# A change to a kernel

A Trainium2 kernel in raw Bass. Each change is traced through the code before it is run; then its result is given, and at the end why.

## The inputs

From the reference program:

~~~python
D_MODEL = 2048
BATCH = 1
SEQ = 256
DEPTH = 1
CHUNK = 64
HEAD_DIM = 64
N_HEADS_A = 16
N_KV_A = 4
GROUP_A = N_HEADS_A // N_KV_A
WINDOW = 128
WINDOW_CHUNKS = WINDOW // CHUNK
N_HEADS_B = 16
IDX_HEADS = 16
IDX_DIM = 64
TOPK = 256
QBLOCK = 128
NUM_BUCKETS = 32
MAX_DISTANCE = 128
FFN_DIM = 5504
EPS = 1e-6
Q_A_W = N_HEADS_A * HEAD_DIM
KV_A_W = N_KV_A * HEAD_DIM
Q_B_W = N_HEADS_B * HEAD_DIM
KV_B_W = HEAD_DIM
QI_W = IDX_HEADS * IDX_DIM
KI_W = IDX_DIM
WI_W = IDX_HEADS
IN_SIZES = (Q_A_W, KV_A_W, KV_A_W, Q_B_W, KV_B_W, KV_B_W, QI_W, KI_W, WI_W, D_MODEL, D_MODEL)
IN_COLS = sum(IN_SIZES)
SPLIT_POINTS = tuple(int(v) for v in np.cumsum(IN_SIZES)[:-1])
kernel_name = "hybrid_swa_sink_dsa_macaron_block"
_drawn_inputs = setup_inputs
def setup_inputs(seed: int = 0) -> dict:
    key = jax.random.key(seed)
    ks = jax.random.split(key, 24)
    f32 = jnp.float32
    def w(k, shape, fan_in):
        return jax.random.normal(k, shape, f32) * (fan_in ** -0.5)
    def gain(k, shape):
        return 1.0 + 0.1 * jax.random.normal(k, shape, f32)
    L = DEPTH
    return {
        "x": jax.random.normal(ks[0], (BATCH, SEQ, D_MODEL), f32),
        "norm_ffn1": gain(ks[1], (L, D_MODEL)),
        "w1_ffn1": w(ks[2], (L, D_MODEL, FFN_DIM), D_MODEL),
        "w3_ffn1": w(ks[3], (L, D_MODEL, FFN_DIM), D_MODEL),
        "w2_ffn1": w(ks[4], (L, FFN_DIM, D_MODEL), FFN_DIM),
        "norm_mix": gain(ks[5], (L, D_MODEL)),
        "w_in": w(ks[6], (L, D_MODEL, IN_COLS), D_MODEL),
        "q_norm_a": gain(ks[7], (L, HEAD_DIM)),
        "k_norm_a": gain(ks[8], (L, HEAD_DIM)),
        "sinks_a": 0.5 * jax.random.normal(ks[9], (L, N_HEADS_A), f32),
        "q_norm_b": gain(ks[10], (L, HEAD_DIM)),
        "k_norm_b": gain(ks[11], (L, HEAD_DIM)),
        "rel_bias": 0.5 * jax.random.normal(ks[12], (NUM_BUCKETS, N_HEADS_A + N_HEADS_B), f32),
        "w_branch_a": w(ks[13], (L, Q_A_W, D_MODEL), Q_A_W),
        "w_branch_b": w(ks[14], (L, Q_B_W, D_MODEL), Q_B_W),
        "w_out": w(ks[15], (L, D_MODEL, D_MODEL), D_MODEL),
        "norm_ffn2": gain(ks[16], (L, D_MODEL)),
        "w1_ffn2": w(ks[17], (L, D_MODEL, FFN_DIM), D_MODEL),
        "w3_ffn2": w(ks[18], (L, D_MODEL, FFN_DIM), D_MODEL),
        "w2_ffn2": w(ks[19], (L, FFN_DIM, D_MODEL), FFN_DIM),
    }
def setup_inputs(seed=0):
    import zlib
    import numpy as np
    out = dict(_drawn_inputs(seed))
    spreads = {}
    factors = {'q_norm_a': 6.531, 'k_norm_a': 7.277, 'sinks_a': 8.0, 'q_norm_b': 4.942, 'k_norm_b': 5.361}
    for name, (base, spread) in spreads.items():
        noise = np.random.default_rng([zlib.crc32(name.encode()), seed]).standard_normal(out[name].shape)
        drawn = base * np.exp(spread * noise) if base else spread * noise
        out[name] = __import__('jax').numpy.asarray(drawn.astype(out[name].dtype))
    for name, factor in factors.items():
        out[name] = (out[name] * factor).astype(out[name].dtype)
    return out
~~~

## The kernel

This version passes the check below. Parts that the changes do not touch are left out, as marked.

~~~python
import concourse.bass as bass
from concourse import mybir
from contextlib import ExitStack
def macaron_block(nc, t, out):
    f32 = mybir.dt.float32
    f32r = mybir.dt.float32r
    ALU = mybir.AluOpType
    ACT = mybir.ActivationFunctionType
    AX = mybir.AxisListType
    P = 128
    S, D = t["x"].shape
    F = t["w1_ffn1"].shape[1]
    M = S // P
    N = 512
    KD = D // P
    KF = F // P
    XN = D // N
    FN = F // N
    TAIL = F - FN * N
    PAIR = 2
    RING = 4
    EPS = 1e-6
    HD = 64
    HEADS, KV, GROUP = 16, 4, 4
    IDX = 16
    TOPK = 64
    QA, KA, VA, QB, KB, VB, QI, KI, WI, GATES = 0, 1024, 1280, 1536, 2560, 2624, 2688, 3712, 3776, 3792
    HEAD_COLS = [KB, KB + 2 * N, KB + N]
    SHORT = GATES - HEAD_COLS[1]
    IN_CHUNKS = 8 + 2 * XN
    IN_UNITS = KD // PAIR
    MASKED = -1e30
    TAKEN = -3e38
    REL = 384
    JOBS = [("a", 0), ("a", 1), ("b", 0), ("b", 1)]
    FIRST_JOB = 3
    WARM_UP = 3
    FIRST_HEAD = 3
    PER_GATE_STEPS = 25
    UP_UNITS = 2 * KD // PAIR
    DOWN_UNITS = (KF + 1) // PAIR
    UP1 = 0
    DOWN1 = UP1 + (FN + 1) * UP_UNITS
    IN = DOWN1 + XN * DOWN_UNITS
    BRANCH = IN + IN_CHUNKS * IN_UNITS
    OUT = BRANCH + XN * IN_UNITS
    UP2 = OUT + XN * IN_UNITS
    DOWN2 = UP2 + (FN + 1) * UP_UNITS
    ALL_UNITS = DOWN2 + XN * DOWN_UNITS
    TURN_UP1 = XN - 1
    TURN_DOWN1 = TURN_UP1 + FN + 1
    TURN_IN = TURN_DOWN1 + XN
    TURN_BRANCH = TURN_IN + XN
    TURN_OUT = TURN_BRANCH + XN
    DIRECT = 3
    TURN_UP2 = TURN_OUT + XN
    TURN_DOWN2 = TURN_UP2 + FN + 1
    def in_pairs(w):
        return w.rearrange("(u k p) n -> u p k n", k=PAIR, p=P)
    with ExitStack() as ctx:
        def sb(name, shape, dt=f32):
            return ctx.enter_context(nc.sbuf_tensor(name, shape, dt))
        def pb(name, shape):
            return ctx.enter_context(nc.psum_tensor(name, shape, f32))
        def sem(name):
            return ctx.enter_context(nc.semaphore(name))
# ... lines 67 to 72 left out
        pending = sb("pending", [P, M, N])
        silu = sb("silu", [P, M, N])
        gain = sb("gain", [P, D])
        ident = sb("ident", [P, P])
# ... lines 77 to 95 left out
        den_all = sb("den_all", [P, GROUP])
        G_BYTES = (KF + 1) * S * 4
        MIXER = 2 * KD * S * 4
        TEMPS = MIXER + M * 2 * D * 4
        region = nc.sbuf_base
        arena = sb("arena", [P, (TEMPS + 25600) // 4])
        region = (region + 31) // 32 * 32
        def at(name, shape, offset, dt=f32):
            return nc.alloc_sbuf_tensor_at(name, shape, dt, offset=region + offset)
        g_high = at("g_high", [P, KF + 1, S], 0, f32r)
        g_low = at("g_low", [P, KF + 1, S], G_BYTES, f32r)
        proj = at("proj", [P, M, GATES], 0)
        m_high = at("m_high", [P, KD, S], 0, f32r)
        m_low = at("m_low", [P, KD, S], KD * S * 4, f32r)
        gates = at("gates", [P, M, 2 * D], MIXER)
        heads = at("heads", [P, M, 10, HD], TEMPS)
        qt_a = at("qt_a", [P, 2, S], TEMPS + 5120)
        qt_b = at("qt_b", [P, 2, S], TEMPS + 7168)
        kt_a = at("kt_a", [P, S], TEMPS + 9216)
        kt_b = at("kt_b", [P, S], TEMPS + 10240)
        kt_i = at("kt_i", [P, S], TEMPS + 11264)
        bias_a = at("bias_a", [P, GROUP, S], TEMPS + 12288)
        bias_b = at("bias_b", [P, GROUP, S], TEMPS + 16384)
        bias_b0 = at("bias_b0", [P, GROUP, P], TEMPS + 20480)
        score = at("score", [P, P + S], TEMPS + 22528)
        work = at("work", [P, P + S], TEMPS + 24064)
        onehot = at("onehot", [32, REL], 0)
        table = at("table", [32, 32], 2048)
        line = at("line", [32, REL], 4096)
        logits = pending[:].rearrange("p m n -> p (m n)")
        probs_t = silu[:].rearrange("p m n -> p (m n)")
        relu_sb = silu[:].rearrange("p m n -> p (m n)")[:, 0:2 * REL].rearrange("p (a n) -> p a n", a=2)
        head_squares = gain[:, 0:M * 10 * HD]
        qt_i = gain[:, 0:4 * S].rearrange("p (b n) -> p b n", b=4)
        bias_dram = nc.dram_tensor("bias_dram", (P, 2 * HEADS, S), f32, kind="Internal").ap()
        line_dram = nc.dram_tensor("line_dram", (32, REL), f32, kind="Internal").ap()
        pair_a = pb("pair_a", [P, M, N])
        pair_b = pb("pair_b", [P, M, N])
        turn = pb("turn", [P, N // P, S])
        att = pb("att", [P, M * N])
        turn_flat = turn[:].rearrange("p b n -> p (b n)")
        att_turn = att[:].rearrange("p (b n) -> p b n", b=N // P)
        raw_landed = [sem(f"raw_landed{i}") for i in range(RING)]
        high_ready = sem("high_ready")
        low_ready = sem("low_ready")
        units_done = sem("units_done")
        consts_in = sem("consts_in")
        ident_in = sem("ident_in")
        gain_in = sem("gain_in")
        first_gain_in = sem("first_gain_in")
        zeros_made = sem("zeros_made")
        x_in = [sem(f"x_in{i}") for i in range(XN)]
        x_ready = sem("x_ready")
        x_squared = sem("x_squared")
        small_done = sem("small_done")
        rstd_ready = sem("rstd_ready")
        silu_ready = sem("silu_ready")
        pending_ready = sem("pending_ready")
        turned = sem("turned")
        turned_high = sem("turned_high")
        turned_low = sem("turned_low")
        out_done = sem("out_done")
        settled = sem("settled")
        table_in = sem("table_in")
        line_made = sem("line_made")
        line_copied = sem("line_copied")
        line_saved = sem("line_saved")
        bias_saved = sem("bias_saved")
        columns_out = sem("columns_out")
        idx_staged = sem("idx_staged")
        idx_keys_normed = sem("idx_keys_normed")
        idx_keys_ready = sem("idx_keys_ready")
        idx_q_turned = sem("idx_q_turned")
        idx_q_ready = sem("idx_q_ready")
        idx_logits = sem("idx_logits")
        idx_relu = sem("idx_relu")
        idx_scored = sem("idx_scored")
        selected = sem("selected")
        bias_in_a = sem("bias_in_a")
        bias_in_b = sem("bias_in_b")
        bias_a_ready = sem("bias_a_ready")
        bias_b_ready = sem("bias_b_ready")
        copied = sem("copied")
        copied_b0 = sem("copied_b0")
        heads_staged = sem("heads_staged")
        heads_normed = sem("heads_normed")
        heads_turned = sem("heads_turned")
        qk_a_turned = sem("qk_a_turned")
        gains_ready = sem("gains_ready")
        qk_ready = sem("qk_ready")
        logits_made = sem("logits_made")
        logits_biased = sem("logits_biased")
        top_ready = sem("top_ready")
        probs_ready = sem("probs_ready")
        probs_turned = sem("probs_turned")
        probs_t_ready = sem("probs_t_ready")
        values_made = sem("values_made")
        y_ready = sem("y_ready")
        merged_a = sem("merged_a")
        block = ctx.enter_context(nc.Block())
        def place(base, c, per, u):
            return (base + u) % RING, c * (per // RING) + (base // RING + u // RING)
        def count(base, c, per, u):
            return c * per + (base + u + 1)
        @block.sync
        def _(sp):
            def load(view, col, cols, base, c, per, u, first=False):
                slot, _ = place(base, 0, per, u)
                behind = count(base, c, per, u) - RING
                if not isinstance(col, int):
                    col = sp.snap(col)
                if not isinstance(behind, int):
                    behind = sp.snap(behind)
                if not first:
                    sp.wait_ge(low_ready, behind)
                sp.dma_start(w_raw[:, slot, 0:view.shape[1], 0:cols],
                             view[:, :, bass.ds(col, cols)]).then_inc(raw_landed[slot], 16)
            def load_x(n):
                sp.dma_start(x_sb[:, :, n * N:(n + 1) * N],
                             t["x"].rearrange("(m p) d -> p m d", p=P)[:, :, n * N:(n + 1) * N]).then_inc(x_in[n], 16)
            def load_up(w1, w3, base, c, col, first=False):
                for u in range(UP_UNITS):
                    if first and u in (0, 2):
                        load_x(u // 2)
                    if first and u == RING:
                        load_x(2)
                        load_x(3)
                    w = in_pairs(w1 if u < UP_UNITS // 2 else w3)
                    load(w[u % (UP_UNITS // 2)], col, N, base, c, UP_UNITS, u, first and u < RING)
            def load_down(w2, base, n, col, half):
                for u in range(DOWN_UNITS):
                    k0 = u * PAIR * P
                    k1 = min(F, k0 + PAIR * P)
                    load(w2[k0:k1, :].rearrange("(k p) n -> p k n", p=P), col, N, base, n,
                         2 * DOWN_UNITS, half * DOWN_UNITS + u)
            def load_ffn(name, up, down, first):
                w1, w3, w2 = t["w1_" + name], t["w3_" + name], t["w2_" + name]
                load_up(w1, w3, up, 0, 0, first)
                with sp.Fori(1, FN) as c:
                    load_up(w1, w3, up, c, c * N)
                load_up(w1, w3, up, FN, F - N)
                with sp.Fori(0, XN // 2) as n:
                    for half in range(2):
                        load_down(w2, down, n, n * (2 * N) + half * N, half)
            def load_chunk(w, col, base, c, per, u0):
                for u in range(IN_UNITS):
                    load(w[u], col, N, base, c, per, u0 + u)
            load_ffn("ffn1", UP1, DOWN1, True)
            w_in = in_pairs(t["w_in"])
            for s in range(3):
# ... lines 246 to 261 left out
        def _(act):
            def weights_high(base, c, per, u, k=PAIR, first=False):
                slot, filled = place(base, c, per, u)
                act.wait_ge(raw_landed[slot], filled * 16 + 16)
                if not first:
                    act.wait_ge(units_done, count(base, c, per, u) - RING)
                nc.scalar.activation(w_high[:, slot, 0:k], w_raw[:, slot, 0:k], ACT.Copy).then_inc(high_ready, 1)
            def settle():
                act.sem_inc(settled, 1)
            def part_high(dst, number, src=turn):
                act.wait_ge(turned, number + 1)
                settle()
                nc.scalar.activation(dst, src[:], ACT.Copy).then_inc(turned_high, 1)
            def square(n, number):
                act.wait_ge(x_ready, number + 1)
                act.wait_ge(x_squared, XN + number)
                for m in range(M):
                    last = nc.scalar.activation(silu[:, m, :], x_sb[:, m, bass.ds(n * N, N)], ACT.Square,
                                                accum_out=ssq[:, m, bass.ds(n, 1)])
                last.then_inc(x_squared, 1)
            def silu_of_chunk(base, c, done, cols, turn0):
                act.wait_ge(units_done, count(base, c, UP_UNITS, UP_UNITS // 2 - 1))
                act.wait_ge(rstd_ready, done)
                act.wait_ge(pending_ready, c + turn0)
                for m in range(M):
                    last = nc.scalar.activation(silu[:, m, 0:cols], pair_a[:, m, 0:cols], ACT.Silu,
                                                scale=rstd[:, m:m + 1])
                last.then_inc(silu_ready, 1)
            def ffn(up, down, turn_up, turn_down, done, x0, direct, final):
                with act.Fori(0, FN) as c:
                    for b in range(2, UP_UNITS + 2):
                        weights_high(up, c, UP_UNITS, b + RING)
                        if b == UP_UNITS // 2 - 1:
                            silu_of_chunk(up, c, done, N, turn_up + 1 - direct)
                    if not final:
                        act.wait_ge(line_saved, 16)
                    part_high(g_high[:, bass.ds(c * 4, 4), :], c + (turn_up + 1))
                for b in range(2, UP_UNITS + 2):
                    weights_high(up, FN, UP_UNITS, b + RING)
                    if b == UP_UNITS // 2 - 1:
                        silu_of_chunk(up, FN, done, TAIL, turn_up + 1 - direct)
                part_high(g_high[:, FN * 4:FN * 4 + 4, :], turn_down)
                for n in range(XN):
                    for b in range(2, DOWN_UNITS + 2):
                        v = n * DOWN_UNITS + b + RING
                        if down + v >= ALL_UNITS:
                            continue
                        weights_high(down, 0, 2, v, k=1 if v < XN * DOWN_UNITS and v % DOWN_UNITS == DOWN_UNITS - 1 else PAIR)
                        if b == DOWN_UNITS - 1:
                            pass
                        if b == DOWN_UNITS - 1 and not final:
                            square(n, x0 + n)
                    if not final:
                        part_high(h_high[:, 4 * n:4 * n + 4, :], turn_down + 1 + n)
                    else:
                        act.wait_ge(x_ready, x0 + n + 1)
                        act.dma_start(out.rearrange("(m p) d -> p m d", p=P)[:, :, n * N:(n + 1) * N],
                                      x_sb[:, :, n * N:(n + 1) * N]).then_inc(out_done, 16)
            act.dma_start(ident[:], t["ident"]).then_inc(ident_in, 16)
            act.sem_inc(silu_ready, 1)
            def first_square(n):
                act.wait_ge(x_in[n], 16)
                if n:
                    act.wait_ge(x_squared, n)
                for m in range(M):
                    last = nc.scalar.activation(silu[:, m, :], x_sb[:, m, n * N:(n + 1) * N], ACT.Square,
                                                accum_out=ssq[:, m, n:n + 1])
                last.then_inc(x_squared, 1)
            def first_unit(u):
                weights_high(UP1, 0, UP_UNITS, u, first=u < RING)
            def first_part(n):
                part_high(h_high[:, 4 * n:4 * n + 4, :], n)
            first_unit(0)
            first_part(0)
            first_unit(1)
            first_square(0)
            first_unit(2)
            first_square(1)
            first_part(1)
            first_unit(3)
            first_square(2)
            first_unit(4)
            first_part(2)
            first_square(3)
            first_unit(5)
            first_part(3)
            act.wait_ge(line_made, 1)
            nc.scalar.activation(line[:], att[0:32, 0:REL], ACT.Copy).then_inc(line_copied, 1)
            ffn(UP1, DOWN1, TURN_UP1, TURN_DOWN1, 1, 0, 0, False)
            def columns(s, cols, col, done):
                act.wait_ge(units_done, done)
                act.wait_ge(rstd_ready, 2)
                settle()
                pair = pair_b if s % 2 else pair_a
                for m in range(M):
                    last = nc.scalar.activation(proj[:, m, bass.ds(col, cols)], pair[:, m, 0:cols], ACT.Copy,
                                                scale=rstd[:, m:m + 1])
                last.then_inc(columns_out, 1)
            def gate_columns(s, col, done):
                act.wait_ge(units_done, done)
                settle()
                pair = pair_b if s % 2 else pair_a
                for m in range(M):
                    last = nc.scalar.activation(gates[:, m, bass.ds(col, N)], pair[:, m, :], ACT.Tanh,
                                                scale=rstd_half[:, m:m + 1])
                last.then_inc(columns_out, 1)
            for s in range(3):
                for b in range(2 if s == 0 else 0, IN_UNITS):
                    weights_high(IN, 0, IN_UNITS, s * IN_UNITS + b + RING)
                    if s == 2 and b == 6:
                        act.wait_ge(gains_ready, 1)
                        act.wait_ge(heads_turned, 1)
                        nc.scalar.activation(kt_i[:], att[:, 0:S], ACT.Copy)
                        nc.scalar.activation(kt_b[:], att[:, N:N + S], ACT.Copy, scale=gains[:, 3:4]).then_inc(idx_keys_ready, 1)
                columns(s, SHORT if s == 1 else N, HEAD_COLS[s], IN + (s + 1) * IN_UNITS)
            act.sem_inc(idx_relu, 2)
            with act.Fori(0, 2) as j:
                for b in range(2 * IN_UNITS):
                    weights_high(IN + 3 * IN_UNITS, j, 2 * IN_UNITS, b + RING)
                    if b == FIRST_HEAD - 1:
                        act.wait_ge(idx_q_turned, j + 1)
                        nc.scalar.activation(qt_i, turn[:], ACT.Copy).then_inc(idx_q_ready, 1)
                    if FIRST_HEAD <= b < FIRST_HEAD + 8:
                        h = b - FIRST_HEAD
                        act.wait_ge(idx_logits, j * 8 + (h + 1))
                        act.wait_ge(idx_scored, j * 8 + (h + 1))
                        nc.scalar.activation(relu_sb[:, h % 2, :], att[:, (h % 2) * N:(h % 2) * N + REL],
                                             ACT.Relu).then_inc(idx_relu, 1)
                    if b % IN_UNITS == IN_UNITS - 1:
                        half = b // IN_UNITS
                        columns(3 + half, N, j * (2 * N) + half * N, j * (2 * IN_UNITS) + (IN + (4 + half) * IN_UNITS))
            for b in range(IN_UNITS):
                weights_high(IN, 0, IN_UNITS, 7 * IN_UNITS + b + RING)
            columns(7, N, 4 * N, IN + 8 * IN_UNITS)
            def exps(i, job, kind, m):
                k = S if m else P
                buf = job % 2
                act.wait_ge(top_ready, i * 4 + (job + 1))
                for r in range(GROUP):
                    last = nc.scalar.activation(logits[:, r * k:(r + 1) * k], logits[:, r * k:(r + 1) * k], ACT.Exp,
                                                bias=neg_top[:, buf, r:r + 1], accum_out=den[:, buf, r:r + 1])
                if kind == "a":
                    last = nc.scalar.activation(sink_exp[:, buf, :], sink_gap[:, buf, :], ACT.Exp)
                last.then_inc(probs_ready, 1)
            with act.Fori(0, XN) as i:
                for b in range(2 * IN_UNITS):
                    for job, (kind, m) in enumerate(JOBS):
                        if b == FIRST_JOB + 3 * job + 1:
                            exps(i, job, kind, m)
# ... lines 411 to 415 left out
                    if b == FIRST_JOB + 4:
                        act.wait_ge(heads_turned, i + 2)
                        nc.scalar.activation(qt_b[:], att_turn[:, 0:2, :], ACT.Copy, scale=gains[:, 2:3]).then_inc(qk_ready, 1)
                    for job, (kind, m) in enumerate(JOBS):
                        if b == FIRST_JOB + 3 * job + 2:
                            blocks = GROUP * (2 if m else 1)
# ... lines 422 to 447 left out
            part_high(h_high[:, 4 * (XN - 1):4 * XN, :], TURN_UP2)
            ffn(UP2, DOWN2, TURN_UP2, TURN_DOWN2, 3, 2 * XN, DIRECT, True)
            act.wait_ge(out_done, 16 * XN)
        @block.vector
        def _(dve):
            class Steps:
                def __init__(self, base=0):
                    self.base, self.k = base, 0
                @property
                def n(self):
                    return self.base + self.k
                def issue(self, instruction):
                    self.k += 1
                    instruction.then_inc(small_done, 1)
                def wait_but(self, left):
                    dve.wait_ge(small_done, self.n - left)
                def step(self, instruction):
                    self.issue(instruction)
                    self.wait_but(0)
            small = Steps()
            def rsqrt(y, v, tmp, steps):
                i32 = mybir.dt.int32
                steps.step(nc.vector.tensor_scalar(y.bitcast(i32), v.bitcast(i32), 1, None, ALU.logical_shift_right))
                steps.step(nc.vector.tensor_scalar(y.bitcast(i32), y.bitcast(i32), -1.0, float(0x5f3759df), ALU.mult, ALU.add))
                for _ in range(3):
                    steps.step(nc.vector.tensor_tensor(tmp, y, y, ALU.mult))
                    steps.step(nc.vector.scalar_tensor_tensor(tmp, tmp, -0.5, v, ALU.mult, ALU.mult))
                    steps.step(nc.vector.scalar_tensor_tensor(y, tmp, 1.5, y, ALU.add, ALU.mult))
            def weights_low(base, c, per, u, k=PAIR):
                slot, _ = place(base, c, per, u)
                dve.wait_ge(high_ready, count(base, c, per, u))
                nc.vector.tensor_tensor(w_low[:, slot, 0:k], w_raw[:, slot, 0:k], w_high[:, slot, 0:k].bitcast(f32),
                                        ALU.subtract).then_inc(low_ready, 1)
            def part_low(dst, high, number, src=turn):
                dve.wait_ge(turned_high, number + 1)
                nc.vector.tensor_tensor(dst, src[:], high.bitcast(f32), ALU.subtract).then_inc(turned_low, 1)
            def head_norms(buf, ss, v, r, count_heads, steps):
                n = M * count_heads
                steps.step(nc.vector.tensor_reduce(ss[:, 0:n], head_squares[:, 0:n * HD].rearrange("p (h d) -> p h d", d=HD),
                                                   AX.X, ALU.add))
                steps.step(nc.vector.tensor_scalar(v[:, 0:n], ss[:, 0:n], 1.0 / HD, EPS, ALU.mult, ALU.add))
                rsqrt(r[:, 0:n], v[:, 0:n], ss[:, 0:n], steps)
                return nc.vector.tensor_tensor(buf, buf, r[:, 0:n].rearrange("p (m h) -> p m h", m=M).unsqueeze(3)
                                               .to_broadcast([P, M, count_heads, HD]), ALU.mult)
            def norm_factor(number):
                dve.wait_ge(x_squared, number * XN)
                small.step(nc.vector.tensor_reduce(mean[:], ssq[:], AX.X, ALU.add))
                small.step(nc.vector.tensor_scalar(mean[:], mean[:], 1.0 / D, EPS, ALU.mult, ALU.add))
                rsqrt(rstd[:], mean[:], root[:], small)
                nc.vector.tensor_scalar(rstd_half[:], rstd[:], 0.5, None, ALU.mult).then_inc(rstd_ready, 1)
            def gate(base, c, silus, lo, turn0):
                dve.wait_ge(units_done, count(base, c, UP_UNITS, UP_UNITS - 1))
                dve.wait_ge(silu_ready, c + (silus + 2))
                dve.wait_ge(turned, c + (turn0 + 1))
                for m in range(M):
                    last = nc.vector.scalar_tensor_tensor(pending[:, m, 0:N - lo], pair_b[:, m, 0:N - lo], rstd[:, m:m + 1],
                                                          silu[:, m, 0:N - lo], ALU.mult, ALU.mult)
                last.then_inc(pending_ready, 1)
            def gained(n, blocks_turned, gains_in):
                if gains_in == 1 and n == 0:
                    dve.wait_ge(first_gain_in, 16)
                else:
                    dve.wait_ge(gain_in, 16 * gains_in)
                if blocks_turned:
                    dve.wait_ge(turned, blocks_turned)
                for m in range(M):
                    last = nc.vector.tensor_tensor(pending[:, m, :], x_sb[:, m, n * N:(n + 1) * N],
                                                   gain[:, n * N:(n + 1) * N], ALU.mult)
                last.then_inc(pending_ready, 1)
            def add_to_x(n, factor, done, pair, x_before, blocks_turned=0, gains_in=None):
                dve.wait_ge(units_done, done)
                for m in range(M):
                    x_part = x_sb[:, m, n * N:(n + 1) * N]
                    last = nc.vector.scalar_tensor_tensor(x_part, pair[:, m, :], factor, x_part, ALU.mult, ALU.add)
                last.then_inc(x_ready, 1)
                if gains_in is not None:
                    dve.wait_ge(x_ready, x_before + 1)
                    gained(n, blocks_turned, gains_in)
            def ffn(up, down, turn_up, turn_down, silus, final):
                with dve.Fori(0, FN) as c:
                    for b in range(2, UP_UNITS + 2):
                        weights_low(up, c, UP_UNITS, b + RING)
                        if b == UP_UNITS - 1:
                            gate(up, c, silus, 0, turn_up)
                    part_low(g_low[:, bass.ds(c * 4, 4), :], g_high[:, bass.ds(c * 4, 4), :], c + (turn_up + 1))
                for b in range(2, UP_UNITS + 2):
                    weights_low(up, FN, UP_UNITS, b + RING)
                    if b == UP_UNITS - 1:
                        gate(up, FN, silus, N - TAIL, turn_up)
                part_low(g_low[:, FN * 4:FN * 4 + 4, :], g_high[:, FN * 4:FN * 4 + 4, :], turn_down)
                for n in range(XN):
                    for b in range(2, DOWN_UNITS + 2):
                        v = n * DOWN_UNITS + b + RING
                        if down + v < ALL_UNITS:
                            weights_low(down, 0, 2, v, k=1 if v < XN * DOWN_UNITS and v % DOWN_UNITS == DOWN_UNITS - 1 else PAIR)
                        if b == DOWN_UNITS - 1:
                            add_to_x(n, 0.5, down + (n + 1) * DOWN_UNITS, pair_b if n % 2 else pair_a, n,
                                     turn_down + 1 + n, None if final else 2)
                    if not final:
                        part_low(h_low[:, 4 * n:4 * n + 4, :], h_high[:, 4 * n:4 * n + 4, :], turn_down + 1 + n)
            nc.vector.memset(silu[:], 0.0).then_inc(zeros_made, 1)
            for n, units in enumerate(((0,), (1,), (2, 3, 4), (5,))):
                dve.wait_ge(x_in[n], 16)
                gained(n, n, 1)
                for u in units:
                    weights_low(UP1, 0, UP_UNITS, u)
                part_low(h_low[:, 4 * n:4 * n + 4, :], h_high[:, 4 * n:4 * n + 4, :], n)
            norm_factor(1)
            ffn(UP1, DOWN1, TURN_UP1, TURN_DOWN1, 0, False)
            norm_factor(2)
            dve.wait_ge(consts_in, 16 * 11)
            for s in range(3):
                for b in range(2 if s == 0 else 0, IN_UNITS):
                    weights_low(IN, 0, IN_UNITS, s * IN_UNITS + b + RING)
                    if s == 2 and b == 2:
                        dve.wait_ge(idx_staged, 1)
                        head_norms(heads[:, :, 2:4, :], head_sq, head_var, head_rstd, 2, small).then_inc(idx_keys_normed, 1)
                        small.step(nc.vector.memset(score[:], 0.0))
                        small.step(nc.vector.tensor_scalar(wi_sb[:], proj[:, :, WI:WI + IDX], float(IDX * HD) ** -0.5, None, ALU.mult))
            dve.sem_inc(idx_scored, 2)
            dve.sem_inc(logits_biased, 4)
            dve.sem_inc(y_ready, 1)
            after = small.n
            per = 8
            with dve.Fori(0, 2) as j:
                steps = Steps(j * per + after)
                for b in range(2 * IN_UNITS):
                    weights_low(IN + 3 * IN_UNITS, j, 2 * IN_UNITS, b + RING)
                    if FIRST_HEAD <= b < FIRST_HEAD + 8:
                        h = b - FIRST_HEAD
                        dve.wait_ge(idx_relu, j * 8 + (h + 3))
                        for m in range(M):
                            part = slice(0, P) if m == 0 else slice(P, REL)
                            ins = nc.vector.scalar_tensor_tensor(score[:, part], relu_sb[:, h % 2, part],
                                                                 wi_sb[:, m, bass.ds(j * 8 + h, 1)],
                                                                 score[:, part], ALU.mult, ALU.add)
                            if m == 0:
                                steps.step(ins)
                            else:
                                ins.then_inc(idx_scored, 1)
                                dve.wait_ge(idx_scored, j * 8 + (h + 3))
            assert steps.k == 8
            small = Steps(after + 2 * per)
            def rounds_at(b):
                early = TOPK // 8 - (IN_UNITS - 2)
                return 2 if b < early else 1 if b < IN_UNITS - 2 else 0
            assert sum(rounds_at(b) for b in range(IN_UNITS)) == TOPK // 8
            for m in range(M):
                part = slice(0, P) if m == 0 else slice(P, REL)
                small.step(nc.vector.tensor_tensor(work[:, part], score[:, part], mask_b[:, P:S] if m == 0 else mask_b[:], ALU.add))
            for b in range(IN_UNITS):
                weights_low(IN, 0, IN_UNITS, 7 * IN_UNITS + b + RING)
                for _ in range(rounds_at(b)):
                    parts = (slice(0, P), slice(P, REL))
                    for m in range(M):
                        small.wait_but(1)
                        small.issue(nc.vector.max(best[:, m, :], work[:, parts[m]]))
                    for m in range(M):
                        small.wait_but(1)
                        small.issue(nc.vector.match_replace(work[:, parts[m]], best[:, m, :], work[:, parts[m]], TAKEN))
# ... lines 608 to 611 left out
            with dve.Fori(0, XN) as i:
                steps = Steps(i * per + after)
                def bias_and_top(job, kind, m):
                    k = S if m else P
                    buf = job % 2
                    lg = logits[:, 0:GROUP * k].rearrange("p (r k) -> p r k", k=k)
                    products = att[:].rearrange("p (odd n) -> p odd n", odd=2)[:, :, 0:2 * k].rearrange("p odd (r k) -> p odd r k", k=k)
                    if kind == "a":
                        bias = bias_a[:] if m else bias_a[:, :, P:S]
# ... lines 621 to 649 left out
                for b in range(2 * IN_UNITS):
                    if b == 0:
                        dve.wait_ge(heads_staged, i + 1)
                        head_norms(heads[:], head_sq, head_var, head_rstd, 10, steps).then_inc(heads_normed, 1)
                    for job, (kind, m) in enumerate(JOBS):
                        if b == FIRST_JOB + 3 * job:
                            bias_and_top(job, kind, m)
                    for job, (kind, m) in enumerate(JOBS):
                        if b == FIRST_JOB + 3 * job + 3:
                            divide(job, kind, m)
                    weights_low(IN + 8 * IN_UNITS, i, 2 * IN_UNITS, b + RING)
            assert steps.k == PER_GATE_STEPS, steps.k
            small = Steps(after + XN * steps.k)
            def merge_a(n):
                dve.wait_ge(units_done, BRANCH + n * IN_UNITS + IN_UNITS // 2)
                for m in range(M):
                    last = nc.vector.scalar_tensor_tensor(silu[:, m, :], gates[:, m, n * N:(n + 1) * N], 1.0,
                                                          pair_a[:, m, :], ALU.add, ALU.mult)
                last.then_inc(merged_a, 1)
            def merge_b(n):
                dve.wait_ge(units_done, BRANCH + (n + 1) * IN_UNITS)
                dve.wait_ge(turned, TURN_BRANCH + n + 1)
                for m in range(M):
                    last = nc.vector.scalar_tensor_tensor(pending[:, m, :], gates[:, m, D + n * N:D + (n + 1) * N], 1.0,
                                                          pair_b[:, m, :], ALU.add, ALU.mult)
                small.step(last)
                dve.wait_ge(merged_a, n + 2)
                nc.vector.tensor_tensor(pending[:], pending[:], silu[:], ALU.add).then_inc(pending_ready, 1)
            dve.sem_inc(merged_a, 1)
            for n in range(XN):
                for b in range(IN_UNITS):
                    if n == 0 and b == 0:
                        part_low(h_low[:, 0:4, :], h_high[:, 0:4, :], TURN_BRANCH - 3, att_turn)
                        part_low(h_low[:, 4:8, :], h_high[:, 4:8, :], TURN_BRANCH - 2)
                    weights_low(BRANCH, 0, IN_UNITS, n * IN_UNITS + b + RING)
                    if n == 0 and b in (1, 3):
                        block = {1: 2, 3: 3}[b]
# ... lines 687 to 693 left out
            for n in range(XN):
                for b in range(IN_UNITS):
                    weights_low(OUT, 0, IN_UNITS, n * IN_UNITS + b + RING)
                    if b == 1:
                        lo, hi, k = (h_low, h_high, n - 1) if n else (m_low, m_high, XN - 1)
# ... lines 699 to 701 left out
            for b in range(2):
                weights_low(UP2, 0, IN_UNITS, b + RING)
            part_low(h_low[:, 4 * (XN - 1):4 * XN, :], h_high[:, 4 * (XN - 1):4 * XN, :], TURN_UP2)
            ffn(UP2, DOWN2, TURN_UP2, TURN_DOWN2, FN + 1, True)
        @block.gpsimd
        def _(pool):
            def load_gain(name):
                g = t[name]
                pool.dma_start(gain[:], g.partition_broadcast(P)).then_inc(gain_in, 16)
            def const(dst, src, signal=consts_in):
                pool.dma_start(dst, src).then_inc(signal, 16)
# ... lines 713 to 718 left out
            const(sinks[:], t["sinks_a"].partition_broadcast(P))
            for g, name in enumerate(("q_norm_a", "k_norm_a", "q_norm_b", "k_norm_b")):
                for twice in range(2):
                    const(gains[twice * HD:(twice + 1) * HD, g:g + 1], t[name].rearrange("(d o) -> d o", o=1))
# ... lines 723 to 729 left out
            for g in range(2 * HEADS // GROUP):
                pool.wait_ge(units_done, UP_UNITS * (g + 1))
                pool.dma_start(bias_dram[:, g * GROUP:(g + 1) * GROUP, :].rearrange("p h k -> h p k"),
                               bass.AP(line_dram.tensor, g * GROUP * REL + P - 1,
                                       [[REL, GROUP], [-1, P], [1, S]])).then_inc(bias_saved, 16)
            pool.wait_ge(pending_ready, XN)
            load_gain("norm_mix")
            def load_bias(dst, head, signal):
                pool.dma_start(dst[:], bias_dram[:, bass.ds(head, GROUP), :]).then_inc(signal, 16)
            def over_heads(mask):
                return mask.unsqueeze(1).to_broadcast([P, GROUP, mask.shape[-1]])
# ... lines 741 to 783 left out
            load_gain("norm_ffn2")
        @block.tensor
        def _(pe):
            def turn_pending(number, wait_free=True, direct=0):
                pe.wait_ge(pending_ready, number + (1 - direct))
                if wait_free:
                    pe.wait_ge(turned_low, number)
                for k in range(N // P):
                    for m in range(M):
                        last = nc.tensor.transpose(turn[:, k, m * P:(m + 1) * P], pending[:, m, k * P:(k + 1) * P], ident[:])
                last.then_inc(turned, 1)
            def product(pair, high, low, k, slot, j, lo, first, last_k):
                for m in range(M):
                    for i, (a, w) in enumerate(((high, w_high), (high, w_low), (low, w_high))):
                        last = nc.tensor.matmul(pair[:, m, 0:N - lo], a[:, k, m * P:(m + 1) * P], w[:, slot, j, lo:N],
                                                start=first and i == 0, stop=last_k and i == 2)
                return last
            def unit(base, c, per, u, pair, high, low, k0, kn, lo, first, last_k):
                slot, _ = place(base, 0, per, u)
                pe.wait_ge(low_ready, count(base, c, per, u))
                for j in range(kn):
                    last = product(pair, high, low, k0 + j, slot, j, lo, first and j == 0, last_k and j == kn - 1)
                last.then_inc(units_done, 1)
            def up_chunk(base, c, lo, silus, turn0, direct=0, first=False):
                half = UP_UNITS // 2
                pe.wait_ge(silu_ready, c + (silus + 1))
                for u in range(UP_UNITS):
                    if u == 0 and not first:
                        pe.wait_ge(turned_low, turn0)
                    if first and u % 2 == 0 and u < 2 * XN:
                        pe.wait_ge(turned_low, u // 2 + 1)
                    if u == 6:
                        pe.wait_ge(turned_low, turn0 + 1)
                    unit(base, c, UP_UNITS, u, pair_a if u < half else pair_b, h_high, h_low,
                         (u % half) * PAIR, PAIR, lo, u % half == 0, u % half == half - 1)
                    if first:
                        first_up_turns(u)
                    elif u == 1:
                        turn_pending(c + turn0, direct=direct)
            def down_chunk(base, n, half, turn0):
                if half == 0:
                    pe.wait_ge(silu_ready, base_silus[base])
                for u in range(DOWN_UNITS):
                    if u == 0:
                        pe.wait_ge(turned_low, turn0)
                    if u == DOWN_UNITS - 2:
                        pe.wait_ge(turned_low, turn0 + 1)
                    kn = min(PAIR, KF - u * PAIR)
                    unit(base, n, 2 * DOWN_UNITS, half * DOWN_UNITS + u, pair_b if half else pair_a, g_high, g_low,
                         u * PAIR, kn, 0, u == 0, u == DOWN_UNITS - 1)
                    if u == 1:
                        if base == DOWN2 and (half or n):
                            continue
                        turn_pending(n * 2 + (turn0 + half), direct=DIRECT if base == DOWN2 else 0)
            base_silus = {DOWN1: FN + 2, DOWN2: 2 * FN + 3}
            def first_up_turns(u):
                if u in (0, 2, 4):
                    turn_pending(u // 2 + 1)
                if u == 3:
                    pe.wait_ge(table_in, 32)
                    nc.tensor.matmul(att[0:32, 0:REL], table[:], onehot[:], start=True, stop=True).then_inc(line_made, 1)
            pe.wait_ge(zeros_made, 1)
            for _ in range(WARM_UP):
                nc.tensor.matmul(att[:, 0:N], silu[:, 0, 0:P], silu[:, 1, :], start=True, stop=True)
            pe.wait_ge(ident_in, 16)
            turn_pending(0, False)
            up_chunk(UP1, 0, 0, 0, TURN_UP1, first=True)
            with pe.Fori(1, FN) as c:
                up_chunk(UP1, c, 0, 0, TURN_UP1)
            up_chunk(UP1, FN, N - TAIL, 0, TURN_UP1)
            with pe.Fori(0, XN // 2) as n:
                for half in range(2):
                    down_chunk(DOWN1, n, half, TURN_DOWN1)
            def in_chunk(s, base, c, per, u0, columns_read, cols=N, after_unit=lambda b: None):
                if columns_read is not None:
                    pe.wait_ge(columns_out, columns_read)
                for u in range(IN_UNITS):
                    if u == 6 and s == 0:
                        pe.wait_ge(turned_low, TURN_IN + 1)
                    unit(base, c, per, u0 + u, pair_b if s % 2 else pair_a, h_high, h_low, u * PAIR, PAIR, N - cols,
                         u == 0, u == IN_UNITS - 1)
                    after_unit(u)
            def turn_block(dst, src):
                return nc.tensor.transpose(dst, src, ident[:])
            pe.wait_ge(turned_low, TURN_IN)
            def turn_index_keys(b):
                if b == 6:
                    pe.wait_ge(idx_keys_normed, 1)
                    for m in range(M):
                        turn_block(att[:, m * P:(m + 1) * P], heads[:, m, 0:2, :].rearrange("p h d -> p (h d)"))
                        last = turn_block(att[:, N + m * P:N + (m + 1) * P], heads[:, m, 2:4, :].rearrange("p h d -> p (h d)"))
                    last.then_inc(heads_turned, 1)
            in_chunk(0, IN, 0, IN_UNITS, 0, None, after_unit=lambda b: turn_pending(TURN_IN) if b == 1 else None)
            in_chunk(1, IN, 0, IN_UNITS, IN_UNITS, None, SHORT)
            in_chunk(2, IN, 0, IN_UNITS, 2 * IN_UNITS, 1, after_unit=turn_index_keys)
            with pe.Fori(0, 2) as j:
                def index_stage(b):
                    if b == FIRST_HEAD - 1:
                        pe.wait_ge(idx_staged, j + 2)
                        for k in range(4):
                            for m in range(M):
                                last = turn_block(turn[:, k, m * P:(m + 1) * P], pending[:, m, k * P:(k + 1) * P])
                        last.then_inc(idx_q_turned, 1)
                    if FIRST_HEAD <= b < FIRST_HEAD + 8:
                        h = b - FIRST_HEAD
                        pe.wait_ge(idx_q_ready, j + 1)
                        pe.wait_ge(idx_keys_ready, 1)
                        rows = slice((h % 2) * HD, (h % 2) * HD + HD)
                        col = (h % 2) * N
                        pe.wait_ge(idx_relu, j * 8 + (h + 1))
                        nc.tensor.matmul(att[:, col:col + P], qt_i[rows, h // 2, 0:P], kt_i[rows, 0:P], start=True, stop=True)
                        nc.tensor.matmul(att[:, col + P:col + REL], qt_i[rows, h // 2, P:S], kt_i[rows, :],
                                         start=True, stop=True).then_inc(idx_logits, 1)
                for half in range(2):
                    in_chunk(3 + half, IN + 3 * IN_UNITS, j, 2 * IN_UNITS, half * IN_UNITS, j * 2 + (half + 2),
                             after_unit=lambda b, half=half: index_stage(half * IN_UNITS + b))
            in_chunk(7, IN, 0, IN_UNITS, 7 * IN_UNITS, 6)
            pe.sem_inc(probs_turned, 1)
            with pe.Fori(0, XN) as i:
                def make_logits(job, kind, m):
                    k = S if m else P
                    qt, kt = (qt_a, kt_a) if kind == "a" else (qt_b, kt_b)
                    pe.wait_ge(qk_ready, i * 2 + (1 if kind == "a" else 2))
                    pe.wait_ge(logits_biased, i * 4 + (job + 4))
                    for r in range(GROUP):
                        rows = slice((r % 2) * HD, (r % 2) * HD + HD)
                        col = (r % 2) * N + (r // 2) * k
                        last = nc.tensor.matmul(att[:, col:col + k], qt[rows, r // 2, m * P:(m + 1) * P],
                                                kt[rows, 0:k], start=True, stop=True)
                    last.then_inc(logits_made, 1)
                def turn_probs(job, kind, m):
                    tiles = 2 if m else 1
                    pe.wait_ge(probs_ready, i * 4 + (job + 1))
                    for blk in range(GROUP * tiles):
                        last = turn_block(turn_flat[:, blk * P:(blk + 1) * P], logits[:, blk * P:(blk + 1) * P])
                    last.then_inc(probs_turned, 1)
                def make_values(job, kind, m):
                    tiles = 2 if m else 1
                    pe.wait_ge(probs_t_ready, i * 4 + (job + 1))
                    for r in range(GROUP):
                        for k in range(tiles):
                            v = proj[:, k, bass.ds(i * HD + VA, HD)] if kind == "a" else proj[:, k, VB:VB + HD]
                            blk = r * tiles + k
                            last = nc.tensor.matmul(turn_flat[:, r * HD:(r + 1) * HD], probs_t[:, blk * P:(blk + 1) * P], v,
                                                    start=k == 0, stop=k == tiles - 1)
                    last.then_inc(values_made, 1)
                def attention_stage(b):
                    if b == FIRST_JOB - 1:
# ... lines 932 to 937 left out
                        last.then_inc(qk_a_turned, 1)
                    for job, (kind, m) in enumerate(JOBS):
                        if b == FIRST_JOB + 3 * job + 2:
                            pe.wait_ge(y_ready, i * 4 + (job + 1))
# ... lines 942 to 956 left out
            def branch_chunk(n, turns):
                pe.wait_ge(merged_a, n + 1)
                for u in range(IN_UNITS):
                    half = IN_UNITS // 2
                    if isinstance(n, int):
                        pe.wait_ge(turned_low, TURN_BRANCH - 3 + u // 2 + 1)
                    unit(BRANCH, n, IN_UNITS, u, pair_a if u < half else pair_b, h_high, h_low,
                         u * PAIR, PAIR, 0, u % half == 0, u % half == half - 1)
                    turns(u)
# ... lines 966 to 980 left out
            def first_turns(u):
                if u == 1:
                    turn_y(2)
                if u == 3:
                    turn_pending(TURN_BRANCH, direct=DIRECT)
# ... lines 986 to 1008 left out
def kernel(x, norm_ffn1, w1_ffn1, w3_ffn1, w2_ffn1, norm_mix, w_in, q_norm_a, k_norm_a,
# ... lines 1010 to 1014 left out
    REL = 384
# ... lines 1016 to 1033 left out
    for name, a in given.items():
        a = np.ascontiguousarray(a)
        arrays["in_" + name] = a
        t[name] = nc.dram_tensor("in_" + name, a.shape, mybir.dt.from_np(a.dtype), kind="ExternalInput").ap()
    out = nc.dram_tensor("out", x.shape[1:], mybir.dt.float32, kind="ExternalOutput").ap()
# ... lines 1039 to 1042 left out
~~~

## The check

Each version is built for the chip and then run in the instruction-level simulator with its race detector on. The run must end, and the outputs must be finite and agree with the reference within bounds. A version can fail by a data race, a semaphore race, a deadlock, NaN or inf, wrong values, a read of memory that it has not written, or a refusal by the build. The simulator fills memory that was never written with NaN and refuses most reads of bytes that still belong to an earlier tile.

## Change 1, to the kernel above

~~~diff
--- before.py
+++ after.py
@@ -144,6 +144,7 @@
         gain_in = sem("gain_in")
         first_gain_in = sem("first_gain_in")
         zeros_made = sem("zeros_made")
+        warmed_up = sem("warmed_up")
         x_in = [sem(f"x_in{i}") for i in range(XN)]
         x_ready = sem("x_ready")
         x_squared = sem("x_squared")
@@ -334,15 +335,16 @@
             first_unit(0)
             first_part(0)
             first_unit(1)
+            act.wait_ge(warmed_up, 1)
             first_square(0)
             first_unit(2)
             first_square(1)
             first_part(1)
             first_unit(3)
             first_square(2)
+            first_square(3)
             first_unit(4)
             first_part(2)
-            first_square(3)
             first_unit(5)
             first_part(3)
             act.wait_ge(line_made, 1)
@@ -546,13 +548,28 @@
                     if not final:
                         part_low(h_low[:, 4 * n:4 * n + 4, :], h_high[:, 4 * n:4 * n + 4, :], turn_down + 1 + n)
             nc.vector.memset(silu[:], 0.0).then_inc(zeros_made, 1)
-            for n, units in enumerate(((0,), (1,), (2, 3, 4), (5,))):
+            def first_gained(n):
                 dve.wait_ge(x_in[n], 16)
                 gained(n, n, 1)
-                for u in units:
-                    weights_low(UP1, 0, UP_UNITS, u)
+            def first_unit(u):
+                weights_low(UP1, 0, UP_UNITS, u)
+            def first_part(n):
                 part_low(h_low[:, 4 * n:4 * n + 4, :], h_high[:, 4 * n:4 * n + 4, :], n)
+            first_gained(0)
+            first_unit(0)
+            first_part(0)
+            first_unit(1)
+            first_gained(1)
+            first_unit(2)
+            first_part(1)
+            first_gained(2)
+            first_unit(3)
+            first_unit(4)
+            first_part(2)
+            first_gained(3)
+            first_unit(5)
             norm_factor(1)
+            first_part(3)
             ffn(UP1, DOWN1, TURN_UP1, TURN_DOWN1, 0, False)
             norm_factor(2)
             dve.wait_ge(consts_in, 16 * 11)
@@ -843,10 +860,14 @@
                     pe.wait_ge(table_in, 32)
                     nc.tensor.matmul(att[0:32, 0:REL], table[:], onehot[:], start=True, stop=True).then_inc(line_made, 1)
             pe.wait_ge(zeros_made, 1)
-            for _ in range(WARM_UP):
-                nc.tensor.matmul(att[:, 0:N], silu[:, 0, 0:P], silu[:, 1, :], start=True, stop=True)
+            def warm_up():
+                for _ in range(WARM_UP):
+                    nc.tensor.matmul(att[:, 0:N], silu[:, 0, 0:P], silu[:, 1, :], start=True, stop=True)
+            warm_up()
             pe.wait_ge(ident_in, 16)
             turn_pending(0, False)
+            warm_up()
+            pe.sem_inc(warmed_up, 1)
             up_chunk(UP1, 0, 0, 0, TURN_UP1, first=True)
             with pe.Fori(1, FN) as c:
                 up_chunk(UP1, c, 0, 0, TURN_UP1)
~~~

### Trace

1. The diff, hunk by hunk.
 - (a) A semaphore `warmed_up` is added.
 - (b) Scalar queue: `act.wait_ge(warmed_up, 1)` goes in before `first_square(0)`, and `first_square(3)` moves ahead of `first_unit(4)` and `first_part(2)`. Buffers: `silu`, `ssq`, `x_sb`, `h_high`, `w_high`.
 - (c) Vector queue: the opening loop is unrolled as gained 0, unit 0, part 0, unit 1, gained 1, unit 2, part 1, gained 2, units 3 and 4, part 2, gained 3, unit 5, `norm_factor(1)`, part 3. Buffers: `pending`, `w_low`, `h_low`, `ssq`, `mean`, `rstd`.
 - (d) Tensor queue: the warm-up becomes a function, called a second time after `turn_pending(0, False)`, then `pe.sem_inc(warmed_up, 1)`. It reads `silu` and writes `att[:, 0:N]`.

2. Hunk (a). One more semaphore is created through `sem(...)`. The printed list has about 75 single names plus two small arrays, far below the 256 of a NeuronCore. No other line uses the name `warmed_up`.

3. Hunk (b), values. `first_square(n)` waits `x_in[n]` at 16 and, for n above 0, `x_squared` at n. With square 3 directly after square 2, that wait is `x_squared >= 3`, met by square 2's own increment. The `silu` overwrite and the `ssq` columns 0 to 3 keep their order. Column 3 is written before `norm_factor(1)`, which waits `x_squared >= 4`.

4. Does moving square 3 starve a load? `load_up` issues `load_x(2)` and `load_x(3)` at u == 4, before the load of unit 4. That load waits `low_ready >= 1`, but `x_in[3]` stands ahead of it on the sync queue, so square 3 has no dependence on unit 4. Sync's loads 0 to 3 carry `first`, so nothing holds them.

5. Hunk (c), first trips. `first_gained(0)` waits `x_in[0]` and the first gain, raising `pending_ready` to 1. Tensor's `turn_pending(0, False)` needs that 1 and raises `turned` to 1. Scalar's part 0 gives `turned_high` 1; Vector's part 0 gives `turned_low` 1. `first_gained(1)` waits `turned >= 1` before overwriting `pending`, so the transposes have finished reading it. `pending_ready` becomes 2.

6. Middle trips. Tensor unit 0 needs `low_ready` 1 and `turned_low` 1. Then `turn_pending(1)` needs `pending_ready` 2 and `turned_low` 1, giving `turned` 2. Vector's unit 2 needs `high_ready` 3, which is Scalar's unit 2, after `warmed_up` and square 0. Nothing on Tensor between `turn_pending(0)` and `sem_inc` waits for Scalar, so no cycle forms. Vector's part 1 needs `turned_high` 2, after Scalar's square 1 and `turned` 2. Tensor's unit 2 then has `turned_low` 2 and `low_ready` 3. `turn_pending(2)` has `pending_ready` 3 from gained 2, which itself needs only `turned` 2.

7. Last trips. Scalar's unit 4 needs `units_done >= 5 - 4 = 1` and slot 0's second fill; its part 2 needs `turned` 3, after Tensor's unit 2. Scalar's unit 5 needs `units_done` 2. On Vector, part 2 gives `turned_low` 3, gained 3 gives `pending_ready` 4, and unit 5 takes `high_ready` 6. Tensor's unit 4 needs `low_ready` 5 and `turned_low` 3, then turns block 3, giving `turned` 4. Scalar's part 3 follows, and Vector's part 3 sees `turned_high` 4. Tensor at u == 6 waits `turned_low >= 4`, after `norm_factor(1)`, whose four squares are already issued. No deadlock appears here.

8. Does moving `norm_factor(1)` break the counted steps? `small` still issues the same number of steps, each followed by `wait_but(0)`. `part_low` does not use `small_done`. `rstd_ready` still reaches 1, and it covers all four squares before `silu_of_chunk` overwrites `silu`.

9. Hunk (d), PSUM. The second set writes `att[:, 0:N]`, one 2 KiB bank, with `start=True`. The later line-table matmul in the same bank also starts afresh on the same engine, and Scalar reads `att[0:32, 0:REL]` only after `line_made`, attached to that matmul. `turn` is a different tensor, so Scalar's part 0 does not meet this write. The operand shapes are unchanged.

10. Hunk (d), the read of `silu`. The memset precedes it through `zeros_made`. The open side is write-after-read: Scalar's `first_square(0)` writes `silu[:, 0, :]` and `silu[:, 1, :]`, while all three new matmuls read `silu[:, 0, 0:P]` and `silu[:, 1, :]`. Previously the warm-up preceded the transposes, whose `last.then_inc(turned, 1)` fires on completion; Scalar's part 0 waited on it. As matmuls complete in program order, that covered the old reads. The new reads come after that increment, so `turned` 1 says nothing about them.

11. Does `warmed_up` cover them? The line is `pe.sem_inc(warmed_up, 1)`, a separate instruction attached to no matmul. The Trainium skill's PSUM page states that a sequencer-only semaphore operation waits only for earlier instructions to be dispatched, not completed, and that the increment must sit on the producing matmul or a drain. So `warmed_up` can become 1 with matmuls still streaming `silu`. The printed `sem_inc` calls in the passing code mostly seed credits (`silu_ready`, `idx_relu`, `merged_a`); none printed plainly publishes the end of an engine's reads.

12. Could another wait close it? Between part 0 and `first_square(0)` Scalar has only `first_unit(1)`: `raw_landed[1]` at 16, with `units_done` skipped because of `first=u < RING`. `x_in[0]` comes from a DMA. Tensor's next completion increment is unit 0's `units_done`, and Scalar first waits on it at unit 4, after all four squares. Nothing else orders the last warm-up matmul before the square's write.

13. Weighing. The Vector and Scalar reorderings close by count, and values are harmless, since the warm-up result is discarded. The remaining fault is an unordered read and write of `silu` between Tensor and Scalar, which a race detector should report even where timing hides it. The doubt is whether the simulator treats the standalone increment as retiring behind the matmuls. The forecast is a data race on `silu`.

Verdict before the run: it fails with a data race (chance of passing: 30 in 100).

### Result

The version failed with a data race.

~~~text
RaceCondition: Single-core race (core 0)
WRITE(silu) without proper synchronization with prior op READ(silu) which is PE instruction #14, but this WRITE is only synchronized with PE instructions through #11.
Prior Instruction I-5173 :  PE Matmult out=[dt.float32@att_set:[[1024, 128], [1, 512]]] in=[dt.float32@silu_set+512:[[1024, 128], [1, 512]], dt.float32@silu_set:[[1024, 128], [1, 128]]] start_tensor_calc=True stop_tensor_calc=True tile_size=(128, 128) tile_position=(0, 0) 
Current Instruction I-1613 : ACT Activation wait:S[x_in0]>=16 out=[dt.float32@silu_set:[[1024, 128], [1, 512]], dt.float32@ssq_set:[[8, 128], [1, 1]]] in=[dt.float32@x_sb_set:[[4096, 128], [1, 512]], 0, 1, 0] func=ActivationFunctionType.Square 
~~~

## Trying a fix

Steps 10 to 12 found this fault. PE instruction #14 is the last second-set warm-up matmul, 3 + 8 + 3, reading `silu`. The ACT Square behind `S[x_in0]>=16` writes it, synchronized only through #11, the last transpose. The increment must come from matmul #14's completion.

~~~diff
--- before.py
+++ after.py
@@ -863,10 +863,10 @@
             def warm_up():
                 for _ in range(WARM_UP):
-                    nc.tensor.matmul(att[:, 0:N], silu[:, 0, 0:P], silu[:, 1, :], start=True, stop=True)
+                    last = nc.tensor.matmul(att[:, 0:N], silu[:, 0, 0:P], silu[:, 1, :], start=True, stop=True)
+                return last
             warm_up()
             pe.wait_ge(ident_in, 16)
             turn_pending(0, False)
-            warm_up()
-            pe.sem_inc(warmed_up, 1)
+            warm_up().then_inc(warmed_up, 1)
             up_chunk(UP1, 0, 0, 0, TURN_UP1, first=True)
             with pe.Fori(1, FN) as c:
~~~

The increment now fires when the last warm-up matmul completes. Matmuls complete in program order, so Scalar's existing wait covers all three new reads before `first_square(0)` writes `silu`. The count stays at one, and those matmuls wait for nothing that Scalar issues behind its `warmed_up` wait, so no cycle is added. The remaining risk is a hidden fault in the reordered opening, such as the moved square or `norm_factor(1)`, though the counts there close. Chance of passing: 93 in 100.

The patched version passed the check.

The run confirms the ordering in the simulator; the patched version was not run on a chip. The patch cures the fault by replacing the unattached increment, at the same count, and gives up no part of the change. The increment need not be matmul #14's own, as the try says: a Scalar wait for `units_done` at 1 before `first_square(0)` would also cover the reads, but would order unit 0's products too. No run tested the reordered squares or `norm_factor(1)` alone.

## Why change 1 failed

The Trainium skill's PSUM page gives the rule: a sequencer-only increment waits for prior instructions to be dispatched, not completed, so the increment belongs on the matmul itself, or on a drain behind it.

Before the change, the warm-up reads were protected by the `turned` increment on the last transpose behind them, which Scalar received through `first_part(0)`.

By the PSUM page a chip has the same unordered read and write. The warm-up product is never used, so no wrong output follows from the printed code.

The trace in hindsight. The forecast was right. Steps 10 to 12 decided it, and they hold. The result settles step 13's doubt: the checker does not treat the standalone increment as retiring behind the matmuls.

Step 9 holds: the second set does end before the line-table matmul by program order. Step 2's "about 75 single names" is false: the printed single semaphores, `warmed_up` included, number 56. The conclusion, below 256, stands. Step 6's "needs only `turned` 2" is false: gained 2 also waits for `x_in[2]` and `gain_in` at 16, as it does in the passing kernel. Steps 5 to 7 on deadlock agree with the patched version, whose reordering is the same and whose run ended. No second fault showed.

To carry over. When matmuls are added after the last completion-attached increment, check that the wait guarding reuse of their operands leads back, directly or through another engine's wait, to the completion of the last of those matmuls, of a later matmul or of a drain behind them, not just to a bare `sem_inc`.
